# A change to a kernel

A Trainium2 kernel in raw Bass. Each change is traced through the code before it is run; then its result is given, and at the end why.

## The inputs

From the reference program:

~~~python
D_MODEL = 1024
BATCH = 1
SEQ = 1024
DEPTH = 1
N_BRANCHES = 4
BRANCH_WIDTH = D_MODEL // 4
RMS_EPS = 1e-6
CONV_WIDTH = 4
GLA_HEADS = 4
GLA_DV = BRANCH_WIDTH // GLA_HEADS
GLA_DK = GLA_DV // 2
GLA_RANK = 16
GLA_GATE_NORM = 16.0
GLA_CHUNK = 64
GLA_QK_W = GLA_HEADS * GLA_DK
GLA_V_W = GLA_HEADS * GLA_DV
LRU_WIDTH = BRANCH_WIDTH
LRU_BLOCKS = 4
LRU_C = 8.0
DIFF_HEADS = 4
DIFF_DV = BRANCH_WIDTH // DIFF_HEADS
DIFF_DH = DIFF_DV // 2
DIFF_QK_W = DIFF_HEADS * 2 * DIFF_DH
DIFF_V_W = DIFF_HEADS * DIFF_DV
Q_BLOCK = 128
GDN_HEADS = 4
GDN_DK = BRANCH_WIDTH // GDN_HEADS
GDN_DV = BRANCH_WIDTH // GDN_HEADS
GDN_CHUNK = 64
GDN_QK_W = GDN_HEADS * GDN_DK
GDN_V_W = GDN_HEADS * GDN_DV
IN_SPLITS = (GLA_QK_W, GLA_QK_W, GLA_V_W, GLA_V_W, 2 * GLA_RANK,
             LRU_WIDTH, LRU_WIDTH,
             DIFF_QK_W, DIFF_QK_W, DIFF_V_W,
             2 * GDN_QK_W + GDN_V_W, GDN_V_W, 4 * GDN_HEADS)
D_IN = sum(IN_SPLITS)
MEM_LEN = 256
XATTN_HEADS = 4
TOP_K = 2
~~~

The reference program's inputs, by name, type and shape:

~~~text
x: float32 [1, 1024, 1024]
mem: float32 [1, 256, 1024]
mix_norm: float32 [1, 1024]
w_in: float32 [1, 1024, 3120]
gla_lr_up: float32 [1, 2, 16, 128]
gla_lr_bias: float32 [1, 2, 128]
gla_norm: float32 [1, 64]
lru_conv_w: float32 [1, 4, 256]
lru_conv_b: float32 [1, 256]
lru_w_a: float32 [1, 2, 4, 64, 64]
lru_b_a: float32 [1, 2, 256]
lru_w_x: float32 [1, 2, 4, 64, 64]
lru_b_x: float32 [1, 2, 256]
lru_lambda: float32 [1, 2, 256]
diff_lq1: float32 [1, 32]
diff_lk1: float32 [1, 32]
diff_lq2: float32 [1, 32]
diff_lk2: float32 [1, 32]
diff_norm: float32 [1, 64]
gdn_conv_w: float32 [1, 4, 768]
gdn_a_log: float32 [1, 2, 4]
gdn_dt_bias: float32 [1, 2, 4]
gdn_norm: float32 [1, 64]
merge_w: float32 [1, 4, 1024, 1024]
merge_b: float32 [1, 4, 1024]
branch_up: float32 [1, 4, 256, 1024]
mix_out: float32 [1, 1024, 1024]
xattn_norm: float32 [1, 1024]
mem_norm: float32 [1, 1024]
xattn_wq: float32 [1, 1024, 1024]
xattn_wkv: float32 [1, 1024, 2048]
xattn_wo: float32 [1, 1024, 1024]
moe_norm: float32 [1, 1024]
moe_w_group: float32 [1, 1024, 4]
moe_b_group: float32 [1, 4]
moe_w_expert: float32 [1, 1024, 32]
moe_b_expert: float32 [1, 32]
moe_w1: float32 [1, 32, 1024, 512]
moe_w3: float32 [1, 32, 1024, 512]
moe_w2: float32 [1, 32, 512, 1024]
final_norm: float32 [1024]
~~~

## The kernel

This version passes the check below. Parts that the changes do not touch are left out, as marked.

~~~python
import math
from contextlib import ExitStack
import concourse.bass as bass
from concourse import mybir
P = 128
T = 1024
D = 1024
KT = D // P
TT = T // P
NH = 4
WS = 256.0
GSCALE = 1 / 16
NLAND = 4
EARLY = (2, 3, 4, 5)
LATE = (0, 3)
PAIRS_AT = {(3, 6, 0, 0): [(0, 2)], (3, 6, 0, 1): [(1, 2)], (3, 6, 0, 3): [(2, 2)], (3, 6, 1, 1): [(3, 2)], (3, 6, 1, 3): [(4, 2)],
            (3, 7, 0, 1): [(5, 2)], (3, 7, 0, 3): [(6, 2)], (3, 7, 1, 2): [(7, 0)]}
PSCALE = 16.0
NE = 32
NG = 4
GE = NE // NG
DE = D // 2
KE = DE // P
# ... lines 24 to 29 stand in the diff
U32 = mybir.dt.uint32
ALU = mybir.AluOpType
ACT = mybir.ActivationFunctionType
AX = mybir.AxisListType
EPS = 1e-6
LN_EXP = "natural_log_exp_and_others"
SILU = "silu_and_others"
GQ, GK, GV, GOG, GLR = 0, 128, 256, 512, 768
LX, LG = 800, 1056
DQ, DK, DV = 1312, 1568, 1824
NQKV, NZ, NBA = 2080, 2848, 3104
C_MERGEB = 0
C_LRB = 32
C_LCW = 34
C_LCB = 42
C_LBA = 44
C_LBX = 48
C_LAM = 52
C_GCW = 56
C_MGAIN = 80
NCOLS = 88
R_GLAN, R_DIFFN, R_GDNN = 0, 64, 128
R_ALOG, R_DTB = 192, 200
R_DL = 208
R_BG, R_BE = 336, 340
NROWS = 372
class Counter:
    def __init__(self, sem, name, known):
        self.sem, self.name, self.n, self.known, self.found = sem, name, 0, known, {}
    def mark(self, *key):
        self.n += 1
        assert key not in self.found, (self.name, key)
        self.found[key] = self.n
        return self.sem, 1
    def at(self, *key):
        if self.known is None:
            return self.sem, 1
        return self.sem, self.known[self.name][key]
    def last(self):
        return self.sem, self.n
def plan_panels(A):
    panels = []
    def kview(w):
        return w.rearrange("(k p) n -> p k n", p=P)
    def add(name, parts, groups):
        nk = max(k0 + s.shape[1] for s, k0, c0 in parts)
        panels.append(dict(name=name, parts=parts, nk=nk, groups=groups))
    w_in = kview(A["w_in"])
    def fm(name, c, n=2):
        return [(name, jt, half) for jt in range(n) for half in range(2)]
# ... lines 80 to 134 left out
    at = [0]
# ... lines 136 to 228 left out
    for tt in range(TT):
        late += [("norm_tile", "x1", tt)] + [None] * 3
    late += [None] * (64 + 32 + 18 - late.count(None))
    last = 2 * NH - 1
# ... lines 233 to 245 left out
def build(nc, A, out, known):
# ... lines 247 to 257 left out
    with ExitStack() as ctx:
        def sem(name):
            return ctx.enter_context(nc.semaphore(name))
        def counter(name):
            if name not in counters:
                counters[name] = Counter(sem(name), name, known)
            return counters[name]
# ... lines 265 to 286 left out
        at = [0]
# ... lines 288 to 304 left out
        SG_OFF = take(2048)
        SG = [f32(SG_OFF + 512 * s, 512) for s in range(4)]
        gain_row = f32(SG_OFF, D)
        BR = take(0)
        BR_N = 52992 - BR
        X = f32(BR + 8192, TT, D)
# ... lines 311 to 447 left out
        f_ss, f_r = f32(o + 580, TT), f32(o + 588, TT)
# ... lines 449 to 477 left out
        YG = [f32(H_OFF + 8192 * k, TT, D) for k in range(2)]
        XH_OUT = [YG[0][:, tt, :] for tt in range(TT)]
# ... lines 480 to 565 left out
        gain_in = sem("gain_in")
        GAINS = ["x", "mem", "x1", "x2"]
# ... lines 568 to 612 left out
        def make_hi(e, m, half):
# ... lines 614 to 619 left out
            nc.scalar.activation(half_of(pieces(e, m)[0], half), half_of(XLAND[m], half), ACT.Copy, scale=WS).then_inc(w_hi[m], 1)
# ... lines 621 to 636 left out
        def _(pe):
            for step in schedule:
# ... lines 639 to 986 left out
                elif what in ("x2_tile", "x2_last"):
                    tt = step[1] if what == "x2_tile" else TT
                    v, a, q = counter("vec_norm"), counter("act_norm"), counter("pe_norm")
                    if tt < TT:
# ... lines 991 to 995 left out
                        for k in range(KT):
                            tr = nc.tensor.transpose(PS[:, 2 + 2 * (tt % 2) + k // 4, (k % 4) * P:(k % 4) * P + P],
                                                     X[:, tt, k * P:k * P + P], ident)
# ... lines 999 to 1087 left out
        def _(sp):
            for step in schedule:
                if step[0] == "norm_stats" and step[1] == "x":
                    for tt in (4 * step[2] + 1, 4 * step[2] + 3):
                        sp.dma_start(X[:, tt, :], A["x"][tt * P:tt * P + P, :]).then_inc(x_in[tt], 16)
                    if step[2] == 0:
                        continue
# ... lines 1095 to 1121 left out
                            sp.dma_start(QSTACK[h % 2][to, m, :], DQT[j // 2][rows_of, h // 2, :]).then_inc(stack_in[h], 16)
                elif step[0] == "early_in":
                    sp.wait_ge(*counter("vec_fin").at("done", "gdn"))
                    for s in range(2):
                        sp.wait_ge(gate_out[s], 16 * len(early) // 2)
                    for m, n in enumerate(early):
                        sp.dma_start(early_gate(kind_of[n]), A["early_gates"][m]).then_inc(gate_in, 16)
                elif step[0] == "x_again":
                    tt = step[1]
                    if tt == 0:
                        sp.wait_ge(*counter("pe_fin").at("tr", "gdn", 1))
                        sp.wait_ge(*counter("vec_fin").at("y", 3))
                    sp.dma_start(X[:, tt, :], A["x"][tt * P:tt * P + P, :]).then_inc(x_again, 16)
                elif step[0] == "mem_again":
                    sp.wait_ge(*pe_mm.at(g_of["up", 2, KT - 1, 1]))
                    for tt in range(2):
                        sp.dma_start(MEM[:, tt, :], A["mem"][tt * P:tt * P + P, :]).then_inc(mem_in, 16)
                elif step[0] == "experts_first":
                    sp.wait_ge(*pe_mm.at(g_of["wq", 7, 1]))
                    sp.wait_ge(*counter("vec_merge").at(g_of["up", 3, KT - 1, 1]))
                    sp.dma_start(WR, A["router_w"].rearrange("(k p) n -> p k n", p=P)).then_inc(wr_in, 16)
                    for m in range(3):
                        for half in range(2):
                            sp.dma_start(half_of(XLAND[m], half), half_of(WSRC[m][:, 0], half)).then_inc(w_in[m][half], 16)
                elif step[0] == "x2_rows":
                    for tt in range(4):
                        sp.wait_ge(*counter("vec_norm").at("x2", "xh", tt))
                        sp.dma_start(XH_D[tt * P:tt * P + P, :], XN[tt]).then_inc(xhat_out[tt], 16)
            for tt in range(4, TT):
                sp.wait_ge(*counter("act_norm").at("x2", "xh", tt))
                sp.dma_start(XH_D[tt * P:tt * P + P, :], XN[tt]).then_inc(xhat_out[tt], 16)
            sp.dma_start(gain_row, A["gains"][4].partition_broadcast(P)).then_inc(gain_in, 16)
            def load(e, m, done):
                for half in range(2):
                    sp.wait_ge(w_lo[m], 2 * done - 1 + half)
                    sp.dma_start(half_of(XLAND[m], half).unsqueeze(1), WSRC[m][:, bass.ds(e, 1), half * (KT, KT, KE)[m] // 2:(half + 1) * (KT, KT, KE)[m] // 2])\
                        .then_inc(w_in[m][half], 16)
            def ahead(e, s, n):
                for m in range(2):
                    if not (isinstance(e, int) and e >= NE - 2):
                        load(e + 2, m, e + 2)
                if not (known_to_be(e, 0) or known_to_be(e, NE - 1)):
                    load(e + 1, 2, e + 1)
            def load_beyond(e, j):
                for tt in range(TT):
                    sp.wait_ge(low_in[tt], 16)
                expert = sp.value_load(OVI[0:1, bass.ds(j, 1)], min_val=0, max_val=NE - 1)
                for m in range(3):
                    load(expert, m, e)
            experts(sp, lambda: [load(1, m, 1) for m in range(3)], ahead, lambda: None)
# ... lines 1172 to 1178 stand in the diff
        for i, p in enumerate(panels):
            for k in range(0, p["nk"], 2):
                c = chunk0[i] + k // 2
                n_land[c % NLAND] += 16 * sum(k0 <= k < k0 + s.shape[1] for s, k0, c0 in p["parts"])
                landed[c] = n_land[c % NLAND]
        @block.scalar
        def _(act):
            S = nc.scalar
            for step in schedule:
                what = step[0]
                if what == "conv":
                    i, j = step[1:]
                    c = chunk0[i] + j
                    act.wait_ge(land[c % NLAND], landed[c])
                    if j == 0 and i >= 2:
                        act.wait_ge(*pe_mm.at(last_group[i - 2]))
                    wide = max(c0 + s.shape[2] for s, _, c0 in panels[i]["parts"])
                    S.activation(W[i % 2][0][:, 2 * j:2 * j + 2, 0:wide], LAND[c % NLAND][:, :, 0:wide],
                                 ACT.Copy, scale=WS).then_inc(*act_hi.mark(c))
                elif what == "evac":
                    i, g = step[1:]
                    n = gid[i, g]
                    kind = kind_of[n]
                    name = kind[0]
                    bank = bank_of(n)
                    e = counter("act_evac")
                    if name not in ("mix", "wo"):
                        act.wait_ge(*pe_mm.at(n))
                    if n in kept:
                        if n == kept[0]:
                            act.wait_ge(*counter("vec_gdn").at("state", TT - 1, 1))
                        S.activation(early_gate(kind), bank, ACT.Tanh, scale=0.5 / WS,
                                     bias=half_b[:, 8 * kind[1] + kind[2]:8 * kind[1] + kind[2] + 1]).then_inc(*e.mark(n))
                    elif name == "gate":
                        slot = gate_no[n] % 2
                        if gate_no[n] >= 2 and gates[gate_no[n] - 2] in early:
                            act.wait_ge(gate_out[slot], 16 * sum(m < n and gate_no[m] % 2 == slot for m in early))
                        elif gate_no[n] >= 2:
                            act.wait_ge(*counter("vec_evac").at(up_of(gates[gate_no[n] - 2])))
                        if n == g_of["gate", 1, 0, 0]:
                            act.wait_ge(par_in, 16 * N_PAR)
                            S.activation(half_b, cols[:, C_MERGEB:C_MERGEB + 32], ACT.Copy, scale=0.5).then_inc(*counter("act_bias").mark("half"))
                            act.wait_ge(*counter("act_bias").at("half"))
                        S.activation(SG[gate_no[n] % 2], bank, ACT.Tanh, scale=0.5 / WS,
                                     bias=half_b[:, 8 * kind[1] + kind[2]:8 * kind[1] + kind[2] + 1]).then_inc(*e.mark(n))
                        if n in early:
                            act.wait_ge(*e.at(n))
                            S.dma_start(A["early_gates"][early.index(n)], SG[slot]).then_inc(gate_out[slot], 16)
                    elif name in ("wk", "wv", "wq"):
                        if name == "wk" and g == 0:
# ... lines 1229 to 1238 left out
                        S.activation(dst, src, ACT.Copy, scale=1 / WS).then_inc(*e.mark(n))
                    elif name in ("mix", "wo"):
# ... lines 1241 to 1244 left out
                        for s in range(2):
# ... lines 1246 to 1248 left out
                            S.activation(SQ[:, 0:256], X[:, tt, kind[1] * 256:kind[1] * 256 + 256], ACT.Square,
                                         accum_out=norm_sq[:, tt, kind[1]:kind[1] + 1]).then_inc(*c.mark(name, kind[1], tt))
                    elif name != "up":
# ... lines 1252 to 1282 left out
                        S.activation(dst, src, ACT.Copy, scale=1 / WS).then_inc(*e.mark(n))
                elif what == "x2_tile":
# ... lines 1285 to 1289 left out
                    for b in range(2):
                        S.activation(XT2[tt % 2][0][:, 4 * b:4 * b + 4, :], PS[:, 2 + 2 * (tt % 2) + b, :].rearrange("p (k n) -> p k n", k=4),
                                     ACT.Copy).then_inc(*a.mark("x2", "hi", tt, b))
# ... lines 1293 to 1300 left out
                elif what == "router_prep":
                    act.wait_ge(*counter("vec_norm").at("x1", "xh", TT - 1))
                    S.dma_start(gain_row, A["gains"][GAINS.index("x2")].partition_broadcast(P)).then_inc(gain_in, 16)
                    act.wait_ge(*counter("vec_route").at("router_gain"))
                    S.activation(WRP[0], WR, ACT.Copy, scale=WS).then_inc(*counter("act_route").mark("router_w"))
                elif what == "norm_stats":
                    which, n = step[1:]
                    a = counter("act_norm")
                    if which == "x" and n == 0:
                        S.preload_act_table_set(LN_EXP)
                        for tt in range(0, TT, 2):
                            S.dma_start(X[:, tt, :], A["x"][tt * P:tt * P + P, :]).then_inc(x_in[tt], 16)
                            if tt == 2:
                                S.dma_start(gain_row, A["gains"][0].partition_broadcast(P)).then_inc(gain_in, 16)
                        for tt in (0, 2):
# ... lines 1316 to 1318 left out
                            S.activation(SQ, X[:, tt, :], ACT.Square, accum_out=norm_ss[:, tt:tt + 1]).then_inc(*a.mark(which, "sq", tt))
# ... lines 1320 to 1334 left out
                elif what == "norm_sq" and step[1] % 2 == 0:
# ... lines 1336 to 1339 left out
                    S.activation(SQ, X[:, tt, :], ACT.Square, accum_out=norm_ss[:, tt:tt + 1]).then_inc(*a.mark("x", "sq", tt))
# ... lines 1341 to 1347 left out
                elif what == "norm_tile":
# ... lines 1349 to 1354 left out
                    for b in range(2):
                        S.activation(dst[0][:, 4 * b:4 * b + 4, tt * P:tt * P + P],
                                     PS[:, 2 + 2 * (tt % 2) + b, :].rearrange("p (k n) -> p k n", k=4), ACT.Copy)\
                            .then_inc(*a.mark(which, "hi", tt, b))
                    if which == "mem" and tt == 1:
                        act.wait_ge(*counter("vec_norm").at("mem", "xh", 1))
                        S.dma_start(gain_row, A["gains"][GAINS.index("x1")].partition_broadcast(P)).then_inc(gain_in, 16)
# ... lines 1362 to 1386 left out
                elif what == "lru_fin":
# ... lines 1388 to 1392 left out
                    S.activation(Y[0][0], LHS, ACT.Copy).then_inc(*a.mark("yhi"))
# ... lines 1394 to 1411 left out
                elif what == "gla_kt":
                    d = step[1]
                    a, v, q = counter("act_gla"), counter("vec_gla"), counter("pe_gla")
                    for b in range(2):
# ... lines 1416 to 1418 left out
                        S.activation(KTM[:, 4 * b:4 * b + 4, :], PS[:, 6 + b, :].rearrange("p (c n) -> p c n", c=4), ACT.Copy)\
                            .then_inc(*a.mark("ktm", d, b))
                elif what == "gla_o":
                    d, i = step[1:]
                    if d == 0:
                        act.wait_ge(*counter("pe_gla").at("o", d, i))
                        S.activation(GO[:, i, :], PS[:, 7, 0:256], ACT.Copy).then_inc(*counter("act_gla").mark("o", d, i))
# ... lines 1426 to 1451 left out
                elif what == "fin_tr":
# ... lines 1453 to 1457 left out
                    for ft in range(2):
                        act.wait_ge(*counter("pe_fin").at("tr", br, ft))
                        S.activation(Y[slot][0][:, ft, :], PS[:, 2 + 2 * ft:4 + 2 * ft, :].rearrange("p a b -> p (a b)"),
                                     ACT.Copy).then_inc(*a.mark("yhi", br, ft))
# ... lines 1462 to 1477 left out
                elif what == "diff_tr":
# ... lines 1479 to 1483 left out
                    S.activation(DAT[u % 2][0][:, 4 * r:4 * r + 4, :], PS[:, 6 + r, :].rearrange("p (k n) -> p k n", k=4), ACT.Copy,
                                 scale=PSCALE).then_inc(*a.mark("at", u, r))
                elif what == "diff_pv":
# ... lines 1487 to 1490 left out
                    S.activation(DO[:, qt, h * 64:h * 64 + 64], PS[:, 6, 0:64], ACT.Copy, scale=d_rl[u % 2][:, 0:1])\
# ... lines 1492 to 1516 left out
                elif what == "gdn_tm":
                    s = step[1]
                    a, v, q = counter("act_gdnp"), counter("vec_gdnp"), counter("pe_gdn")
                    if s != "nq":
                        for j in range(4):
                            act.wait_ge(*q.at("tm", s, j))
                            S.activation((NKT if s == "nk" else NVT)[:, 2 * j:2 * j + 2, :],
                                         PS[:, 2 + j, :].rearrange("p (c n) -> p c n", c=2), ACT.Copy).then_inc(*a.mark("tm", s, j))
# ... lines 1525 to 1537 left out
                elif what == "gdn_rows":
                    a = counter("act_gdnp")
                    act.wait_ge(*counter("pe_gdn").at("rows"))
                    S.activation(GROWS[:, 0, :], PS[0:64, 6, 256:384], ACT.Copy).then_inc(*a.mark("rows"))
# ... lines 1542 to 1551 left out
                elif what == "gdn_a":
# ... lines 1553 to 1566 left out
                    elif part == 2:
                        for d in range(2):
                            act.wait_ge(*v.at("lt", i, d))
                            for b in range(4):
                                bp = slice(32 * b, 32 * b + 32)
                                S.activation(GDIAG[i // 4][bp, 16 * d + 4 * (i % 4):16 * d + 4 * (i % 4) + 4, :], NLT[i % 2][d][bp, :, bp], ACT.Copy)\
                                    .then_inc(*a.mark("diag", i, d, b))
                elif what == "gdn_c":
                    i, part = step[1:]
                    a, v, q = (counter(f"{e}_gdn") for e in ("act", "vec", "pe"))
                    for d in range(2):
# ... lines 1578 to 1586 left out
                        elif part in (2, 3):
                            rows_y, cols_y = OFF[d]
                            if part == 2:
                                act.wait_ge(*q.at("y", i, d, 6))
                                S.activation(NY[d][rows_y, :, cols_y], PS[rows_y, 2 + 3 * d, :].rearrange("p (h n) -> p h n", h=NH)[:, :, cols_y],
                                             ACT.Copy, scale=-1.0).then_inc(*a.mark("yn", i, d, 6))
                            else:
                                act.wait_ge(*q.at("zy", i, d, 6))
                                S.activation(NZ_[d][cols_y, :, rows_y], PS[cols_y, 4 + 3 * d, :].rearrange("p (h n) -> p h n", h=NH)[:, :, rows_y],
                                             ACT.Copy).then_inc(*a.mark("z", i, d, 6))
                        elif part == 4:
                            act.wait_ge(*q.at("wk", i, d))
                            S.activation(NWK[d], PS[:, 2 + 3 * d, 0:256].rearrange("p (t n) -> p t n", t=2), ACT.Copy, scale=-1.0)\
                                .then_inc(*a.mark("wk", i, d))
                        elif part == 6 and i < 4:
                            act.wait_ge(*q.at("o", i, d))
                            S.activation(NO[:, c, :], PS[:, 2 + 3 * d, 0:256], ACT.Copy).then_inc(*a.mark("o", i, d))
# ... lines 1604 to 1648 left out
                elif what == "merged_pair":
# ... lines 1650 to 1655 left out
                    S.activation(MP[0][:, k, cs], merged[:, k, cs], ACT.Copy, scale=0.5 / WS).then_inc(*a.mark("merged", k, h))
                    if (k, h) == (KT - 1, 1):
                        act.wait_ge(*counter("vec_evac").at(g_of["up", 3, KT - 1, 1]))
                        S.dma_start(gain_row, A["gains"][1].partition_broadcast(P)).then_inc(gain_in, 16)
# ... lines 1660 to 1673 left out
                elif what == "xattn_t":
                    g = step[1]
                    a, v, q = (counter(f"{e}_xattn") for e in ("act", "vec", "pe"))
                    for m in range(2):
# ... lines 1678 to 1680 left out
                        S.activation(XPT[g % 2][0][:, m, :], PS[:, 4 + m, :], ACT.Copy).then_inc(*a.mark("pt", g, m))
                elif what == "xattn_o":
# ... lines 1683 to 1685 left out
                    for j in range(2):
                        act.wait_ge(*q.at("o", g, j))
                        S.activation(XO[0][:, 2 * h + j, half * 512:half * 512 + 512], PS[:, 6 + j, :], ACT.Copy)\
# ... lines 1689 to 1692 left out
            for tt in range(4, TT):
                act.wait_ge(*counter("vec_norm").at("x2", "gain", tt))
                S.activation(XN[tt], XN[tt], ACT.Copy, scale=norm_r[:, tt:tt + 1]).then_inc(*counter("act_norm").mark("x2", "xh", tt))
# ... lines 1696 to 1709 left out
            def x_copy(e, s):
                for half in range(2):
                    act.wait_ge(pe_xt, 2 * e + 1 + half)
                    S.activation(XT[s][0][:, 4 * half:4 * half + 4, :], PS[:, half, :].rearrange("p (k n) -> p k n", k=4),
                                 ACT.Copy).then_inc(act_xt, 1)
            def y_copy(e, s, n):
                after(act, y_out[s], 16 * n)
                for half in range(2):
                    act.wait_ge(pe_y, 2 * e + 1 + half)
                    S.activation(YB[s][:, half, :], PS[:, 5 + half, :], ACT.Copy, scale=1 / (WS * GSCALE)).then_inc(act_y, 1)
                act.wait_ge(act_y, 2 * e + 2)
                S.dma_start(YROWS[bass.ds(e * P, P), :], YB[s].rearrange("p a b -> p (a b)")).then_inc(y_out[s], 16)
            def g_copy(e):
                act.wait_ge(pe_gt, e + 1)
                S.activation(GUT[0], PS[:, 4, :].rearrange("p (k n) -> p k n", k=KE), ACT.Copy).then_inc(act_gt, 1)
            def period(e, s, n):
                silu(e)
                more = not known_to_be(e, NE - 1)
                if more:
                    make_hi(e + 1, 0, 0)
                    make_hi(e + 1, 0, 1)
                    make_hi(e + 1, 1, 0)
                    x_copy(e + 1, 1 - s)
                    make_hi(e + 1, 1, 1)
                else:
                    make_hi(e, 2, 0)
                    make_hi(e, 2, 1)
                if not known_to_be(e, 0):
                    y_copy(e - 1, 1 - s, n - 1 + s)
                if more and not known_to_be(e, 0):
                    make_hi(e, 2, 0)
                g_copy(e)
                if more and not known_to_be(e, 0):
                    make_hi(e, 2, 1)
            def block_beyond(e, j):
                for m in range(3):
                    make_hi(e, m, 0)
                    make_hi(e, m, 1)
                x_copy(e, 0)
                silu(e)
                g_copy(e)
                y_copy(e, 0, j + NE // 2)
            experts(act, lambda: x_copy(0, 0), period, lambda: y_copy(NE - 1, 1, NE // 2 - 1))
            act.wait_ge(*v.at("gates"))
            beyond_in_line(act, block_beyond)
            a, v = counter("act_final"), counter("vec_final")
            S.preload_act_table_set(LN_EXP)
            for t0, t1 in BATCHES:
                for tt in range(t0, t1):
                    act.wait_ge(*v.at("sum", tt))
                    S.activation(YG[1][:, tt, :], X[:, tt, :], ACT.Square, accum_out=f_ss[:, tt:tt + 1]).then_inc(*a.mark("sq", tt))
                act.wait_ge(*a.last())
# ... lines 1762 to 1767 stand in the diff
            def log1p(x, z, q, s, c, key, half=1.0):
                dve.wait_ge(*c.last())
                V.tensor_scalar(z, x, 2.0, None, ALU.add).then_inc(*c.mark(key, "d"))
                dve.wait_ge(*c.last())
                V.reciprocal(z, z).then_inc(*c.mark(key, "r"))
                dve.wait_ge(*c.last())
                V.tensor_tensor(z, z, x, ALU.mult).then_inc(*c.mark(key, "z"))
                dve.wait_ge(*c.last())
                V.tensor_tensor(q, z, z, ALU.mult).then_inc(*c.mark(key, "q"))
                dve.wait_ge(*c.last())
                V.tensor_scalar(s, q, 1 / 17, None, ALU.mult).then_inc(*c.mark(key, 17))
                for n in (15, 13, 11, 9, 7, 5, 3):
                    dve.wait_ge(*c.last())
                    V.scalar_tensor_tensor(s, s, 1 / n, q, ALU.add, ALU.mult).then_inc(*c.mark(key, n))
                dve.wait_ge(*c.last())
                V.scalar_tensor_tensor(s, s, 1.0, z, ALU.add, ALU.mult).then_inc(*c.mark(key, 1))
                dve.wait_ge(*c.last())
                V.tensor_scalar(s, s, 2.0 / half, None, ALU.mult).then_inc(*c.mark(key, "s"))
                dve.wait_ge(*c.last())
            for step in schedule:
                what = step[0]
                if what == "conv" and step[1] in by_pool:
                    continue
                elif what == "conv":
                    i, j = step[1:]
                    c = chunk0[i] + j
                    wide = max(c0 + s.shape[2] for s, _, c0 in panels[i]["parts"])
                    dve.wait_ge(*act_hi.at(c))
                    V.scalar_tensor_tensor(W[i % 2][1][:, 2 * j:2 * j + 2, 0:wide], LAND[c % NLAND][:, :, 0:wide], WS,
                                           W[i % 2][0][:, 2 * j:2 * j + 2, 0:wide], ALU.mult, ALU.subtract)\
                        .then_inc(*vec_lo.mark(c))
                elif what == "evac":
                    i, g = step[1:]
                    n = gid[i, g]
                    kind = kind_of[n]
                    name = kind[0]
                    bank = bank_of(n)
                    e = counter("vec_evac")
                    if name == "up":
                        first = kind[1] == 1
                        dst = merged[:, kind[2], kind[3] * 512:kind[3] * 512 + 512]
                        gate = early_gate(kind) if gate_of(n) in early + kept else SG[gate_no[gate_of(n)] % 2]
                        if gate_of(n) in early:
                            dve.wait_ge(gate_in, 16 * len(early))
                        else:
                            dve.wait_ge(*counter("act_evac").at(gate_of(n)))
                        dve.wait_ge(*pe_mm.at(n))
                        if not first:
                            dst = SG[2 + add_no[n] % 2]
# ... lines 1817 to 1825 left out
                    elif name in ("mix", "wo"):
# ... lines 1827 to 1829 left out
                        xs = X[:, 2 * kind[2]:2 * kind[2] + 2, kind[1] * 256:kind[1] * 256 + 256]
# ... lines 1831 to 1849 left out
                elif step == ("norm_stats", "x", 0) or what == "norm_sq" and step[1] % 2:
                    v = counter("vec_norm")
                    for tt in (step[1],) if what == "norm_sq" else (1, 3):
# ... lines 1853 to 1855 left out
                        V.tensor_tensor_reduce(out=XSQ, in0=X[:, tt, :], in1=X[:, tt, :], scale=1.0, scalar=0.0, op0=ALU.mult,
# ... lines 1857 to 1867 left out
                elif what == "x2_gain":
# ... lines 1869 to 1871 left out
                    V.tensor_tensor(XN[tt], X[:, tt, :], gain_row, ALU.mult).then_inc(*counter("vec_norm").mark("x2", "gain", tt))
                elif what == "x2_ss":
# ... lines 1874 to 1877 left out
                    V.tensor_reduce(norm_ss[:, 4 * n:4 * n + 4], norm_sq[:, 4 * n:4 * n + 4, :], AX.X, ALU.add)\
                        .then_inc(*counter("vec_norm").mark("x2", "ss", n))
                elif what == "x2_rows":
                    dve.wait_ge(*counter("act_norm").at("x2", 0, "r"))
                    dve.wait_ge(gain_in, 16 * (GAINS.index("x2") + 1))
                    dve.wait_ge(*counter("pe_xattn").at("o", 2 * NH - 1, 1))
                    for tt in range(4):
                        V.scalar_tensor_tensor(XN[tt], X[:, tt, :], norm_r[:, tt:tt + 1], gain_row, ALU.mult, ALU.mult)\
# ... lines 1886 to 1898 left out
                elif what == "norm_stats" and step[1] == "x1":
                    dve.wait_ge(*counter("act_sq").at("mix", 3, TT - 1))
                    dve.wait_ge(*counter("act_norm").at("mem", "ln"))
                    V.tensor_reduce(norm_ss, norm_sq, AX.X, ALU.add).then_inc(*counter("vec_norm").mark(step[1], "ss"))
                elif what == "norm_rows":
                    which = step[1]
                    src = MEM if which == "mem" else X
                    dve.wait_ge(gain_in, 16 * (GAINS.index(which) + 1))
                    dve.wait_ge(*counter("act_norm").at(which, "r"))
                    for row in range(2):
                        V.scalar_tensor_tensor(row_of(which, row), src[:, row, :], norm_r[:, row:row + 1], gain_row, ALU.mult, ALU.mult)\
                            .then_inc(*counter("vec_norm").mark(which, "xh", row))
                elif what == "norm_tile":
                    which, tt = step[1:]
                    v, a = counter("vec_norm"), counter("act_norm")
                    src = MEM if which == "mem" else X
# ... lines 1915 to 1917 left out
                    if which == "x" and tt == 0:
                        dve.wait_ge(gain_in, 16)
# ... lines 1920 to 1923 left out
                    for row in rows_now:
# ... lines 1925 to 1928 left out
                        V.scalar_tensor_tensor(row_of(which, row), src[:, row, :], norm_r[:, row:row + 1], gain_row, ALU.mult, ALU.mult)\
# ... lines 1930 to 1948 left out
                    V.tensor_tensor(l_s, l_s, l_q, ALU.add).then_inc(*v.mark("sp"))
# ... lines 1950 to 2000 left out
                    V.scalar_tensor_tensor(TA, TA, 0.0, TB, ALU.max, ALU.add).then_inc(*v.mark("sp", d))
# ... lines 2002 to 2058 left out
                elif what == "fin":
# ... lines 2060 to 2064 left out
                    V.tensor_reduce(fin_ss, t3, AX.X, ALU.add).then_inc(*v.mark("ss", br))
# ... lines 2066 to 2070 left out
                        V.scalar_tensor_tensor(o3, o3, f["scale"], bc(gain.unsqueeze(1), P, 32, 64), ALU.mult, ALU.mult)\
# ... lines 2072 to 2091 left out
                elif what == "diff_pre":
# ... lines 2093 to 2097 left out
                    V.tensor_reduce(d_lam[:, 0:2], dots, AX.X, ALU.add).then_inc(*v.mark("dots"))
# ... lines 2099 to 2182 left out
                    V.scalar_tensor_tensor(n_t[0], n_t[0], 0.0, n_la, ALU.max, ALU.add).then_inc(*v.mark("sp"))
# ... lines 2184 to 2289 left out
                elif what == "xattn_s":
                    g = step[1]
                    v, a, q = (counter(f"{e}_xattn") for e in ("vec", "act", "pe"))
                    for j in range(2):
# ... lines 2294 to 2296 left out
                        V.tensor_reduce(x_mx[g % 2][:, 2 * j:2 * j + 2], PS[:, 2 + j, :].rearrange("p (a b) -> p a b", a=2), AX.X, ALU.max)\
# ... lines 2298 to 2333 left out
            def first(dst, diff, w, n, key):
                then(V.scalar_tensor_tensor(w, diff, 0.0, bc(K_DESC[:, 32 - n:32].unsqueeze(1), P, TT, n), ALU.is_ge, ALU.mult), *key, "weighted")
                then(V.tensor_reduce(r_wm, w, AX.X, ALU.max), *key, "first")
# ... lines 2337 to 2343 left out
            then(V.tensor_reduce(r_gm, lg, AX.X, ALU.max), "group_max")
            then(V.tensor_tensor(e4, lg, bc(r_gm.unsqueeze(2), P, TT, NG), ALU.subtract), "group_diff0")
            then(V.scalar_tensor_tensor(w4, e4, 0.0, bc(K_DESC[:, 32 - NG:32].unsqueeze(1), P, TT, NG), ALU.is_ge, ALU.mult), "group_diff")
            then(V.tensor_reduce(r_wm, w4, AX.X, ALU.max), "group_first")
# ... lines 2348 to 2352 left out
            then(V.tensor_reduce(r_m1, r_e, AX.X, ALU.max), "max1")
# ... lines 2354 to 2356 left out
            then(V.tensor_reduce(r_m2, r_e, AX.X, ALU.max), "max2")
# ... lines 2358 to 2367 left out
            then(V.tensor_reduce(r_rank, r_pr, AX.X, ALU.add), "rank")
# ... lines 2369 to 2377 left out
            def slots():
# ... lines 2379 to 2392 left out
                then(V.tensor_reduce(slot_list, r_pr, AX.X, ALU.add), "slot")
                then(V.tensor_tensor(t_ge, bc(slot_list.unsqueeze(2), P, 2 * TT, NOV + 1), bc(K_BLK[:, NE:].unsqueeze(1), P, 2 * TT, NOV + 1), ALU.is_ge),
                     "slot_ge")
                then(V.tensor_reduce(t_sum, t_ge[:, :, 0:NOV], AX.X, ALU.add), "slot_block")
                then(V.scalar_tensor_tensor(t_row, t_sum, -float(P), slot_list, ALU.mult, ALU.add), "slot_row")
                then(V.tensor_scalar(t_row, t_row, -float(P * (NE - 1)), None, ALU.add), "slot_row0")
            def gates():
                slots = SLOT.rearrange("p k t -> p (k t)")
                dve.wait_ge(*a.at("top_exp"))
                then(V.tensor_reduce(r_gs, e4, AX.X, ALU.add), "group_sum")
# ... lines 2403 to 2407 left out
                then(V.tensor_reduce(r_ov[:, 0:16], r_cmp, AX.X, ALU.add), "owners")
# ... lines 2409 to 2441 left out
            def x_copy(e, s):
                for half in range(2):
                    dve.wait_ge(act_xt, 2 * e + 1 + half)
                    ks = slice(4 * half, 4 * half + 4)
                    V.tensor_tensor(XT[s][1][:, ks, :], PS[:, half, :].rearrange("p (k n) -> p k n", k=4), XT[s][0][:, ks, :],
                                    ALU.subtract).then_inc(vec_xt, 1)
            def g_copy(e):
                dve.wait_ge(act_gt, e + 1)
                V.tensor_tensor(GUT[1], PS[:, 4, :].rearrange("p (k n) -> p k n", k=KE), GUT[0], ALU.subtract).then_inc(vec_gt, 1)
            def period(e, s, n):
                more = not known_to_be(e, NE - 1)
                if more:
                    make_lo(e + 1, 0, 0)
                    make_lo(e + 1, 0, 1)
                if known_to_be(e, NE - 2):
                    early_slots()
                    gates()
                if known_to_be(e, NE - 1):
                    rows_beyond()
                g_mul(e)
                if more:
                    make_lo(e + 1, 1, 0)
                    x_copy(e + 1, 1 - s)
                    make_lo(e + 1, 1, 1)
                if not known_to_be(e, 0):
                    make_lo(e, 2, 0)
                if not more:
                    make_lo(e, 2, 1)
                g_copy(e)
                if more and not known_to_be(e, 0):
                    make_lo(e, 2, 1)
                if known_to_be(e, 0):
                    slots()
            def first_rows():
                x_copy(0, 0)
            def block_beyond(e, j):
                for m in range(3):
                    make_lo(e, m, 0)
                    make_lo(e, m, 1)
                x_copy(e, 0)
                g_mul(e)
                g_copy(e)
            experts(dve, first_rows, period, index_beyond)
            beyond_in_line(dve, block_beyond)
            v, a = counter("vec_final"), counter("act_final")
            def sums(t0, t1):
                for tt in range(t0, t1):
                    dve.wait_ge(y_in[tt], 16)
                    V.scalar_tensor_tensor(X[:, tt, :], YG[1][:, tt, :], GATE[:, 1, tt:tt + 1], YG[0][:, tt, :], ALU.mult, ALU.add)\
                        .then_inc(*v.mark("sum", tt))
# ... lines 2492 to 2497 stand in the diff
            for tt in range(TT):
                dve.wait_ge(low_in[tt], 16)
                V.scalar_tensor_tensor(YG[0][:, tt, :], YG[0][:, tt, :], GATE[:, 0, tt:tt + 1], X[:, tt, :], ALU.mult, ALU.add)\
                    .then_inc(*v.mark("low", tt))
            dve.wait_ge(*v.last())
            sums(*BATCHES[0])
            for b in range(1, len(BATCHES)):
                sums(*BATCHES[b])
                results(*BATCHES[b - 1])
            results(*BATCHES[-1])
        @block.gpsimd
        def _(pool):
            G = nc.gpsimd
            c = counter("pool_const")
            def select(dst, src, pattern, base, ch, op, fill, key):
                G.affine_select(out=dst, in_=src, compare_op=op, fill=fill, base=base, pattern=pattern, channel_multiplier=ch)\
                    .then_inc(*c.mark(*key))
            G.memset(ident, 0.0).then_inc(*c.mark("ident0"))
            G.memset(ones, 1.0).then_inc(*c.mark("ones"))
            G.memset(eps_col, EPS).then_inc(*c.mark("eps"))
            G.memset(lneighth, math.log(0.125)).then_inc(*c.mark("cols"))
            ZERO_ROW = f32(YP_OFF, D)
            G.memset(ZERO_ROW, 0.0).then_inc(*c.mark("zero_row"))
            pool.wait_ge(*c.last())
            select(ident, ident, [[-1, P]], 0, 1, ALU.not_equal, 1.0, ("ident",))
            select(inc_f, ones, [[1, P]], 0, -1, ALU.is_ge, 0.0, ("inc_f",))
            select(inc_b, ones, [[-1, P]], 0, 1, ALU.is_ge, 0.0, ("inc_b",))
            select(st_f, ones, [[1, P]], 0, -1, ALU.is_gt, 0.0, ("st_f",))
            select(st_b, ones, [[-1, P]], 0, 1, ALU.is_gt, 0.0, ("st_b",))
            G.memset(bd64, 0.0).then_inc(*c.mark("bd0"))
            G.memset(gla_bd, 0.0).then_inc(*c.mark("gbd0"))
            G.memset(LXP[:, :, 0:2], 0.0).then_inc(*c.mark("pad0"))
            G.memset(LXP[:, :, 2 + T:4 + T], 0.0).then_inc(*c.mark("lxpad"))
            pool.wait_ge(*c.last())
            for s in range(2):
                G.memset(bd64[64 * s:64 * s + 64, 64 * s:64 * s + 64], 1.0).then_inc(*c.mark("bd", s))
                pool.wait_ge(*c.last())
            for h in range(NH):
                G.memset(gla_bd[32 * h:32 * h + 32, 64 * h:64 * h + 64], 1.0).then_inc(*c.mark("gbd", h))
                pool.wait_ge(*c.last())
            G.memset(blk_of, 0.0).then_inc(*c.mark("blk0"))
            pool.wait_ge(*c.last())
            for b in range(4):
                G.memset(blk_of[32 * b:32 * b + 32, b:b + 1], 1.0).then_inc(*c.mark("blk", b))
                pool.wait_ge(*c.last())
            for step in schedule:
                what = step[0]
                if what == "conv" and step[1] in by_pool:
                    i, j = step[1:]
                    chunk = chunk0[i] + j
# ... lines 2548 to 2631 left out
                                pool.wait_ge(diag_out[1], 16)
                            k4 = NKT[:, c_, :].rearrange("p (h n) -> p h n", h=NH)
                            G.tensor_tensor(NKE[d].rearrange("p t (u n) -> p (t u) n", u=2), k4, heads(EG[:, 0, d, c_, :]), ALU.mult)\
                                .then_inc(*po.mark("ke", i, d))
                            G.tensor_tensor(NKD[d].rearrange("p t (u n) -> p (t u) n", u=2), k4, heads(EG[:, 1, d, c_, :]), ALU.mult)\
                                .then_inc(*po.mark("kd", i, d))
                elif what == "experts_first":
                    po = counter("pool_route")
                    pool.wait_ge(*counter("vec_merge").at(g_of["up", 3, KT - 1, 1]))
                    for o_, n, b_, ch in ((0, 32, 32, 0), (32, 32, 0, 0), (64, 16, 0, 0)):
                        G.iota(K_INT[:, o_:o_ + n], pattern=[[-1 if b_ else 1, n]], base=b_, channel_multiplier=ch)\
                            .then_inc(*po.mark("iota", o_))
                    G.iota(K_INT[:, 80:88], pattern=[[P, TT]], base=0, channel_multiplier=1).then_inc(*po.mark("iota_tok"))
                    G.iota(K2_INT[:, 0:NBLK + 1], pattern=[[P, NBLK + 1]], base=0, channel_multiplier=0).then_inc(*po.mark("iota_blk"))
                    G.iota(K2_INT[:, NBLK + 1:NBLK + 1 + P], pattern=[[1, P]], base=0, channel_multiplier=0).then_inc(*po.mark("iota"))
            v = counter("vec_route")
            for tt in range(TT):
                pool.wait_ge(xhat_out[tt], 16)
            pool.wait_ge(*v.at("index"))
            for e in range(NE):
                after(pool, pe_xt, 2 * (e - 1))
                G.indirect_dma_start(XR[e % 2], None, XH_D, bass.IndirectOffsetOnAxis(IDX[:, e:e + 1], 0)).then_inc(rows_in[e % 2], 16)
            pool.wait_ge(*v.at("slots_early_int"))
            pool.wait_ge(y_out[1], 16 * (NE // 2 - 1))
            pool.wait_ge(y_out[0], 16 * NE // 2)
            for m in range(2):
                pool.wait_ge(w_lo[m], 2 * NE)
                pool.wait_ge(w_hi[m], 2 * NE)
            for tt in range(TT):
                G.indirect_dma_start(YG[0][:, tt, :], None, YROWS[0:P * (NE - 1), :], bass.IndirectOffsetOnAxis(SLOT_EARLY[:, tt:tt + 1], 0))\
                    .then_inc(low_in[tt], 16)
            pool.wait_ge(*v.at("gates"))
            number = pool.value_load(OVI[0:1, 16:17], min_val=0, max_val=NOV)
            pool.wait_ge(y_out[1], 16 * NE // 2)
            with pool.If(number > 0):
                for j in range(NOV):
                    with pool.If(number > j):
                        G.indirect_dma_start(XR[0], None, XH_D, bass.IndirectOffsetOnAxis(IDX[:, NE + j:NE + j + 1], 0)).then_inc(rows_in[0], 16)
                        pool.wait_ge(y_out[0], 16 * NE // 2 + 16 * (j + 1))
                pool.wait_ge(*counter("vec_final").at("low", TT - 1))
                for tt in range(TT):
                    G.indirect_dma_start(YG[0][:, tt, :], None, YROWS, bass.IndirectOffsetOnAxis(SLOTU[:, tt:tt + 1], 0)).then_inc(low_again, 16)
                pool.wait_ge(low_again, 16 * TT)
                po = counter("pool_final")
                for tt in range(TT):
                    G.tensor_scalar(YG[0][:, tt, :], YG[0][:, tt, :], GATE[:, 0, tt:tt + 1], None, ALU.mult).then_inc(*po.mark("scaled", tt))
                    pool.wait_ge(*po.last())
                    G.tensor_tensor(YG[0][:, tt, :], YG[0][:, tt, :], X[:, tt, :], ALU.add).then_inc(*po.mark("low", tt))
                pool.wait_ge(*po.last())
# ... lines 2681 to 2686 stand in the diff
    cols[:, C_MGAIN:C_MGAIN + KT] = inputs["moe_norm"][0].reshape(KT, P).T
    cols[:, C_MERGEB:C_MERGEB + 32] = inputs["merge_b"][0].reshape(4 * KT, P).T
    cols[:, C_LRB:C_LRB + 2] = inputs["gla_lr_bias"][0].T
    cols[:, C_LCW:C_LCW + 8] = inputs["lru_conv_w"][0].reshape(4, 2, P).transpose(2, 1, 0).reshape(P, 8)
    cols[:, C_LCB:C_LCB + 2] = inputs["lru_conv_b"][0].reshape(2, P).T
    cols[:, C_LBA:C_LBA + 4] = inputs["lru_b_a"][0].reshape(4, P).T
    cols[:, C_LBX:C_LBX + 4] = inputs["lru_b_x"][0].reshape(4, P).T
    cols[:, C_LAM:C_LAM + 4] = inputs["lru_lambda"][0].reshape(4, P).T
    cols[:, C_GCW:C_GCW + 24] = inputs["gdn_conv_w"][0].reshape(4, 6, P).transpose(2, 1, 0).reshape(P, 24)
    rows = np.concatenate([
        inputs["gla_norm"][0], inputs["diff_norm"][0], inputs["gdn_norm"][0], inputs["gdn_a_log"][0].ravel(),
        inputs["gdn_dt_bias"][0].ravel(), inputs["diff_lq1"][0], inputs["diff_lk1"][0], inputs["diff_lq2"][0],
        inputs["diff_lk2"][0], inputs["moe_b_group"][0], inputs["moe_b_expert"][0]])
    lru_w = np.zeros((P, 8, P), np.float32)
    for d in range(2):
        for gate, name in enumerate(("lru_w_a", "lru_w_x")):
            for b in range(4):
                s = slice(64 * (b % 2), 64 * (b % 2) + 64)
                lru_w[s, 4 * d + 2 * gate + b // 2, s] = inputs[name][0, d, b]
    lr_up = np.zeros((32, 256), np.float32)
    for d in range(2):
        lr_up[16 * d:16 * d + 16, P * d:P * d + P] = inputs["gla_lr_up"][0, d]
    router_w = np.concatenate([inputs["moe_w_group"][0], inputs["moe_w_expert"][0]], axis=1)
    gains = np.stack([inputs["mix_norm"][0], inputs["mem_norm"][0], inputs["xattn_norm"][0], inputs["moe_norm"][0], inputs["final_norm"]])
    return {"cols": cols, "rows": rows, "lru_w": lru_w, "lr_up": lr_up, "gains": gains, "router_w": router_w}
def kernel(**inputs):
    import numpy as np
    import concourse.bacc as _bacc
    from concourse.bass_utils import run_bass_kernel_spmd as _run
    inputs = {n: np.asarray(v) for n, v in inputs.items()}
    arrays = pack_small(inputs, np)
    for n in ("x", "mem", "w_in", "merge_w", "branch_up", "mix_out", "xattn_wkv", "xattn_wq", "xattn_wo"):
        arrays[n] = inputs[n][0]
    for n in ("w1", "w3", "w2"):
        arrays[n] = inputs["moe_" + n][0]
    arrays = {f"in_{n}_dram": np.ascontiguousarray(v) for n, v in arrays.items()}
    def program(known):
        nc = _bacc.Bacc("TRN2", target_bir_lowering=False, num_devices=1)
        A = {n[3:-5]: nc.dram_tensor(n, v.shape, mybir.dt.from_np(v.dtype), kind="ExternalInput").ap()
             for n, v in arrays.items()}
        out = nc.dram_tensor("out_0_dram", (1, T, D), F32, kind="ExternalOutput").ap()
        A["gdn_lq"] = nc.dram_tensor("gdn_lq", (TT, P, 2048), F32, kind="Internal").ap()
        A["early_gates"] = nc.dram_tensor("early_gates", (2 * len(EARLY), P, 512), F32, kind="Internal").ap()
        A["gdn_rows"] = nc.dram_tensor("gdn_rows", (2, 64, P), F32, kind="Internal").ap()
        A["gdn_diag"] = nc.dram_tensor("gdn_diag", (2, 32, 4096), F32, kind="Internal").ap()
        A["gdn_inv"] = nc.dram_tensor("gdn_inv", (2, 2, 32, 4096), F32, kind="Internal").ap()
        A["xhat"] = nc.dram_tensor("xhat", (T, D), F32, kind="Internal").ap()
        A["yrows"] = nc.dram_tensor("yrows", (NBLK * P, D), F32, kind="Internal").ap()
        return nc, build(nc, A, out[0], known)
# ... lines 2736 to 2738 left out
~~~

## The check

Each version is built for the chip and then run in the instruction-level simulator with its race detector on. The run must end, and the outputs must be finite and agree with the reference within bounds. A version can fail by a data race, a semaphore race, a deadlock, NaN or inf, wrong values, a read of memory that it has not written, or a refusal by the build. The simulator fills memory that was never written with NaN and refuses most reads of bytes that still belong to an earlier tile. The race detector takes semaphore waits and drains, with what follows from them, as order. Queue order serves between TensorE's matmuls and transposes, except in the row-tile case below; on another engine it does not order a compute instruction's write after an earlier compute instruction's read, whatever the distance. It also counts as data races, when nothing orders them, two engines on one PSUM bank and 32-partition quadrant, reads included; two matmuls from different row tiles of one tiling mode into one bank and quadrant; and two Pool instructions in which different Q7 cores both read or both write the same 16 partitions, the cores being counted from each operand's start partition. A wait on an engine's compute instruction covers its earlier compute instructions. Most reads of SBUF or PSUM bytes last written under another tensor's name are refused, padding included.

## Change 1, to the kernel above

~~~diff
--- before.py
+++ after.py
@@ -24,6 +24,7 @@
 NOV = (2 * T - 1) // P
 NBLK = NE + NOV
 BATCHES = ((0, 3), (3, 6), (6, 8))
+BY_POOL = (3, 4)
 F32 = mybir.dt.float32
 F16 = mybir.dt.float16
 I32 = mybir.dt.int32
@@ -1172,7 +1173,7 @@
             sp.wait_ge(*counter("vec_route").at("gates"))
             beyond(sp, load_beyond)
             for tt in range(TT):
-                sp.wait_ge(*counter("vec_final").at("out", tt))
+                sp.wait_ge(*counter("pool_final" if tt in BY_POOL else "vec_final").at("out", tt))
                 sp.dma_start(out[tt * P:tt * P + P, :], XH_OUT[tt]).then_inc(out_done, 16)
             sp.wait_ge(out_done, 16 * TT)
         landed, n_land = {}, [0] * NLAND
@@ -1762,6 +1763,10 @@
                 S.activation(f_r[:, t0:t1], f_ss[:, t0:t1], ACT.Ln, scale=1 / D, bias=eps_col).then_inc(*a.mark("ln", t0))
                 act.wait_ge(*a.last())
                 S.activation(f_r[:, t0:t1], f_r[:, t0:t1], ACT.Exp, scale=-0.5).then_inc(*a.mark("r", t0))
+                if t0 == 3:
+                    act.wait_ge(*a.last())
+                    for tt in BY_POOL:
+                        S.activation(XH_OUT[tt], X[:, tt, :], ACT.Copy, scale=f_r[:, tt:tt + 1]).then_inc(*a.mark("scaled", tt))
         @block.vector
         def _(dve):
             V = nc.vector
@@ -2492,6 +2497,8 @@
             def results(t0, t1):
                 dve.wait_ge(*a.at("r", t0))
                 for tt in range(t0, t1):
+                    if tt in BY_POOL:
+                        continue
                     V.scalar_tensor_tensor(XH_OUT[tt], X[:, tt, :], f_r[:, tt:tt + 1], gain_row, ALU.mult, ALU.mult)\
                         .then_inc(*v.mark("out", tt))
             dve.wait_ge(gain_in, 16 * (len(GAINS) + 1))
@@ -2681,6 +2688,10 @@
             for tt in range(TT):
                 G.indirect_dma_start(YG[1][:, tt, :], None, YROWS, bass.IndirectOffsetOnAxis(SLOTU[:, TT + tt:TT + tt + 1], 0))\
                     .then_inc(y_in[tt], 16)
+            pool.wait_ge(gain_in, 16 * (len(GAINS) + 1))
+            for tt in BY_POOL:
+                pool.wait_ge(*counter("act_final").at("scaled", tt))
+                G.tensor_tensor(XH_OUT[tt], XH_OUT[tt], gain_row, ALU.mult).then_inc(*counter("pool_final").mark("out", tt))
     return {n: k.found for n, k in counters.items()}
 def pack_small(inputs, np):
     cols = np.zeros((P, NCOLS), np.float32)
~~~

### Trace

1. The hunks, in order.
 - Constant: `BY_POOL = (3, 4)` is added.
 - SP: the wait before the output DMA of tiles 3 and 4 moves from counter `vec_final` to counter `pool_final`, key `("out", tt)`.
 - Scalar: in the batch with `t0 == 3`, after `("r", 3)`, two `Copy` activations write `XH_OUT[3]` and `XH_OUT[4]` from `X[:, tt, :]`, scaled by `f_r[:, tt:tt + 1]`, and mark `act_final` `("scaled", tt)`.
 - Vector: `results` skips tiles 3 and 4.
 - Pool: after the eight `y_in` gathers, a wait on `gain_in`, then per tile a wait on `act_final` and an in-place multiply of `XH_OUT[tt]` by `gain_row`, marking `pool_final` `("out", tt)`.

2. Batches are (0,3), (3,6), (6,8). Tile 3 and tile 4 both lie in the second, whose `t0` is 3, so the scalar branch runs once and produces both. Vector's `results(0,3)` gives tiles 0, 1, 2; `results(3,6)` gives only 5; `results(6,8)` gives 6 and 7. SP asks `vec_final` for 0, 1, 2, 5, 6, 7 and `pool_final` for 3, 4. Every key that is asked for is marked in the build, so no lookup fails.

3. Does the scalar write of `XH_OUT[3]`, which is `YG[0][:, 3, :]`, meet an unfinished use? Vector's `("low", 3)` writes it, then `dve.wait_ge(*v.last())`, then `sums` reads it for `("sum", 3)`. Scalar passed `act.wait_ge(*v.at("sum", tt))` for tiles 3, 4 and 5 before the squares. That instruction's completion covers the earlier Vector ones, so both the write and the read are finished. The same wait orders tile 4.

4. Does the scalar write meet Pool's earlier work on `YG[0]`? In the conditional block, Pool gathers into `YG[0]`, scales and adds, then executes `pool.wait_ge(*po.last())`, and only afterwards issues the `YG[1]` gathers with `y_in[tt]`. Vector's `sums` waits `y_in[tt]` at 16, and Scalar waits for the sum. The chain is Pool add, gather, sum, copy; it closes that hazard.

5. Are the scalar operands ready? `f_r[:, 3:6]` is written by the `Exp`, and the new `act.wait_ge(*a.last())` waits for exactly that mark, `("r", 3)`. This wait matters, since the Trainium skill's VectorE page reports that a fresh `[P,1]` scalar can be read stale on the same engine. `X[:, 3, :]` was written by `("sum", 3)`, already waited for, and later sums write only tiles 6 and 7. Both activations write fp32 SBUF, legal for this engine.

6. Is Pool's in-place multiply ordered and legal? Its inputs are SBUF, never PSUM, with every operand on the same partition range as its output, so each core keeps its own 16 partitions. `pool.wait_ge(*counter("act_final").at("scaled", tt))` covers the producer. `gain_row` is the final gain: `GAINS` has 4 names, so the wait is 16 · 5 = 80, reached only when all five increments of 16 have landed. Vector already waits on the same value. Vector and Pool both only read `gain_row`, which is no conflict. The product is X · r · gain, the same value up to rounding.

7. Can Pool's new waits hold back something that Scalar needs? All eight `YG[1]` gathers are issued before the first new wait. Sums 3 to 5 need only those, so the data chain has no cycle.

8. Now the numbers of `pool_final`. `Counter.mark` does `self.n += 1` in Python while tracing; it knows nothing of runtime branches. In the block `with pool.If(number > 0):` the code has `po = counter("pool_final")` and, for each of the 8 tiles, marks `("scaled", tt)` and `("low", tt)`. Those give 1 and 2 for tile 0, 7 and 8 for tile 3, 15 and 16 for tile 7. The new marks come after the block on the same counter: `("out", 3)` is 17 and `("out", 4)` is 18.

9. What does the semaphore hold at runtime? If `number > 0`, the block adds 16, then tile 3 brings it to 17 and tile 4 to 18; SP passes. If `number` is 0, none of the 16 increments happens, and the only increments are the two multiplies: 1, then 2. SP's `sp.wait_ge(*counter("pool_final").at("out", 3))` asks for 17. Does anything make up the 16? There is no `Else` on this `If`; hunk positions place the `for tt in range(TT):` of the `YG[1]` gathers directly after `pool.wait_ge(*po.last())`. Apart from the two multiplies, no printed line outside the block increments `pool_final`.

10. Did the code before depend on this number outside the block? Its only printed use is `pool.wait_ge(*po.last())`, itself inside the `If`, so the skipped increments were harmless. The change is the first to read the counter across the branch.

11. Which branch do the inputs take? `number` is loaded from `OVI[0:1, 16:17]` in the range 0 to `NOV`, the count of blocks beyond each expert's first 128 rows. There are 2 · 1024 = 2048 assignments over 32 experts, 64 per expert on average. A block beyond requires one expert with more than 128 rows, twice the mean. The router values are not printed, so this is not certain. The layout of the code, with early slots gathered before `gates` and a repeat only when `number > 0`, suits zero as the common case.

12. With zero, SP sends tiles 0, 1 and 2, then stops at 17 against a semaphore that ends at 2. Tiles 3 to 7 are never sent and the `out_done` wait is never reached.

13. Weighing: buffer hazards, operands and arithmetic close through the `sum`, `y_in`, `scaled` and `gain_in` waits. The one fault is the build-time count that includes 16 conditional increments. It is met whenever no expert overflows, which is likely here; only a routing with overflow would let the version finish. The forecast is a hang at SP's wait for tile 3.

Verdict before the run: it deadlocks (chance of passing: 12 in 100).

### Result

The version deadlocked.

~~~text
DeadlockException: Deadlock detected!
simulate(): machine quiescent with 5 timeline(s) still parked — deadlock:
  The program has branches, so an instruction said to be still to come may never run.
  Core 0: SP is stuck at I-11978 (DMACopy, kernel.py:1177): pool_final (Sem231) is 2 and must be >= 17. PL I-19744 (TensorScalarPtr, kernel.py:2684) would have added 1, but PL has gone past it and it hasn't run.
  Core 0: DVE is stuck at I-19810 (EventSemaphore, just after kernel.py:2502): barrier_Pool_Activation_PE_DVE_SP_release (Sem97) is 0 and must be >= 1. PL I-19815 (EventSemaphore) would add 4, but comes 1 instruction after I-19814, where PL is stuck.
  Core 0: PE is stuck at I-19808 (EventSemaphore): barrier_Pool_Activation_PE_DVE_SP_release (Sem97) is 0 and must be >= 1. PL I-19815 (EventSemaphore) would add 4, but comes 1 instruction after I-19814, where PL is stuck.
  Core 0: PL is stuck at I-19814 (EventSemaphore, just after kernel.py:2694): barrier_Pool_Activation_PE_DVE_SP_gather (Sem96) is 3 and must be >= 4. SP I-19811 (Drain, just after kernel.py:1177) would add 1, but comes 6 instructions after I-11978, where SP is stuck.
  Core 0: ACT is stuck at I-19806 (EventSemaphore, just after kernel.py:1765): barrier_Pool_Activation_PE_DVE_SP_release (Sem97) is 0 and must be >= 1. PL I-19815 (EventSemaphore) would add 4, but comes 1 instruction after I-19814, where PL is stuck.
~~~

## Trying a fix

Steps 8, 9 and 12 found this: SP's 17 at kernel.py:1177 counts the 16 skipped marks, PL I-19744 among them, while `pool_final` ends at 2. The other four wait in the closing barrier. Both `("out", tt)` lines need an unconditional count; `pool_const`, incremented by Pool outside the branch, supplies it.

~~~diff
--- before.py
+++ after.py
@@ -1174,5 +1174,5 @@
             beyond(sp, load_beyond)
             for tt in range(TT):
-                sp.wait_ge(*counter("pool_final" if tt in BY_POOL else "vec_final").at("out", tt))
+                sp.wait_ge(*counter("pool_const" if tt in BY_POOL else "vec_final").at("out", tt))
                 sp.dma_start(out[tt * P:tt * P + P, :], XH_OUT[tt]).then_inc(out_done, 16)
             sp.wait_ge(out_done, 16 * TT)
@@ -2692,5 +2692,5 @@
             for tt in BY_POOL:
                 pool.wait_ge(*counter("act_final").at("scaled", tt))
-                G.tensor_tensor(XH_OUT[tt], XH_OUT[tt], gain_row, ALU.mult).then_inc(*counter("pool_final").mark("out", tt))
+                G.tensor_tensor(XH_OUT[tt], XH_OUT[tt], gain_row, ALU.mult).then_inc(*counter("pool_const").mark("out", tt))
     return {n: k.found for n, k in counters.items()}
 def pack_small(inputs, np):
~~~

`pool_final` then serves only inside its `If`, and SP's two counts no longer depend on the branch. Reusing `pool_const` takes no further semaphore. Its printed earlier increments are waited for by Pool, so the two late ones follow whatever older waits counted. A left-out conditional mark or the same key on `pool_const` is unlikely. Both multiplies had already run; a pass is expected. Chance of passing: 91 in 100.

The patched version passed the check.

The pass confirms that SP's waits for tiles 3 and 4 are met when the branch is skipped; the patched version was not run on a chip. The patch cures the fault, adds no wait and gives up no part of the change. `pool_const` now counts constants and outputs. The forecast's word on left-out marks of `pool_const` was a guess; the run with overflow stays untested.

## Why change 1 failed

The rule comes from the code: `Counter.mark` numbers increments while the program is built, so a count that includes conditional increments is true only if the branch is taken. Before the change the printed waits on that counter stood inside the same `If` as its marks. A chip would be harmed too: the Trainium skill's page on debugging hangs names an unsatisfiable semaphore wait as a cause.

The trace in hindsight. The forecast before the run was right, and by the real cause. Steps 8 and 9 decided it and hold. Steps 3 to 7 found no fault in the buffers and operands, and the patched version keeps those waits and operands, changing only the counter that the multiply marks and SP waits on. Step 11 took `number` to be 0 as likely but not certain, since the routing is not printed; the result settles that doubt, because the conditional `TensorScalarPtr` did not run. Step 9 placed the `YG[1]` gathers outside the `If` from the hunk positions, and the indentation printed in the diff agrees.

To carry over. When a change waits on a build-time counter from outside a runtime branch, check whether any earlier mark on that counter lies inside the branch, and recount the semaphore for the path that skips it.
